# A change to a kernel

A Trainium2 kernel in raw Bass. Each change is traced through the code before it is run; then its result is given, and at the end why.

## The inputs

From the reference program:

~~~python
D_MODEL = 1024
BATCH = 1
SEQ = 256
DEPTH = 1
HEAD_DIM = 64
A_GROUPS = 4
A_WIDTH = A_GROUPS * HEAD_DIM
CHUNK = 128
B_HEADS = 6
B_WIDTH = B_HEADS * HEAD_DIM
DIL_PAIRS = ((128, 1), (512, 4), (2048, 16))
C_HEADS_PER_GROUP = 2
C_GROUPS = len(DIL_PAIRS)
C_HEADS = C_GROUPS * C_HEADS_PER_GROUP
C_WIDTH = C_HEADS * HEAD_DIM
C_DILATIONS = tuple(d for (w, d) in DIL_PAIRS for _ in range(C_HEADS_PER_GROUP))
N_OFFSETS = DIL_PAIRS[0][0] // DIL_PAIRS[0][1] + 1
MIX_WIDTH = A_WIDTH + B_WIDTH + C_WIDTH
IN_WIDTH = 2 * A_WIDTH + 3 * B_WIDTH + 3 * C_WIDTH
Q_BLOCK = 128
D_FF = 2816
CONV_WIDTH = 3
ROPE_THETA = 10000.0
EPS = 1e-6
N_MOD = 6
DEPTH_2 = 2
GRID_W = 64
N_HEADS = 16
N_KV_HEADS = 4
HEAD_DIM_2 = D_MODEL // N_HEADS
GROUP = N_HEADS // N_KV_HEADS
ATTN_QKV = N_HEADS * HEAD_DIM_2 + 2 * N_KV_HEADS * HEAD_DIM_2
GLA_HEADS = 4
GLA_DK = D_MODEL // 2 // GLA_HEADS
GLA_DV = D_MODEL // GLA_HEADS
GLA_QK = GLA_HEADS * GLA_DK
GLA_V = GLA_HEADS * GLA_DV
def setup_inputs(seed=0):
    out = dict(first_inputs(seed))
    for name, value in second_inputs(seed + 1).items():
        if name != "x":
            out[name + "_2"] = value
    return out
def setup_inputs(seed=0):
    import zlib
    import numpy as np
    out = dict(_drawn_inputs(seed))
    spreads = {}
    factors = {'g_sgu': 3.627,
     'conv_b': 2.971,
     'attn_q_norm_2': 8.0,
     'attn_k_norm_2': 6.744,
     'gla_b_gate_2': 3.091,
     'gla_out_norm_2': 3.114}
    for name, (base, spread) in spreads.items():
        noise = np.random.default_rng([zlib.crc32(name.encode()), seed]).standard_normal(out[name].shape)
        drawn = base * np.exp(spread * noise) if base else spread * noise
        out[name] = __import__('jax').numpy.asarray(drawn.astype(out[name].dtype))
    for name, factor in factors.items():
        out[name] = (out[name] * factor).astype(out[name].dtype)
    return out
~~~

## The kernel

This version passes the check below. Parts that the changes do not touch are left out, as marked.

~~~python
from contextlib import ExitStack
import numpy as np
import concourse.bass as bass
from concourse import mybir
ALU = mybir.AluOpType
ACT = mybir.ActivationFunctionType
AX = mybir.AxisListType
F32 = mybir.dt.float32
F32R = mybir.dt.float32r
P = 128
D = 1024
S = 256
KT = D // P
TT = S // P
HD = 64
EPS = 1e-6
D_FF = 2816
FF_STEPS = D_FF // S
MLP_STEPS = 4 * D // S
GLA_IN = 3104
CHUNK = KT * S
# ... lines 22 to 27 stand in the diff
IN_COLS = [1664, 1920, 2176, 512, 768, 1024, 0, 256, 1280, (1536, 2432), 2560]
IN_U, IN_V = 6, 7
# ... lines 30 to 36 stand in the diff
CONST_AT, CONST_COLS = {}, 0
for _name, _w in CONST_W.items():
    CONST_AT[_name] = (CONST_COLS, _w)
    CONST_COLS += _w
FIRST_CONST = CONST_AT["tail"][0]
ROWS = [
    {"c": 8},
    {"b_ada": 48, "g_mix": 8, "g_ffn": 8, "g_final": 8, "g_sgu": 2},
    {"norm_mix": 16, "norm_mlp": 16, "b_gate": 8, "out_norm": 2, "q_norm": 1, "k_norm": 1},
# ... lines 46 to 53 left out
def constants():
    f = np.float32
    r = np.arange(P)
    k, q = r[:, None], r[None, :]
    t = np.arange(S)
    out = {}
    out["ident"] = (k == q)
    out["ones"] = np.ones((P, P))
    out["tail"] = -(k >= q).astype(f)
    out["tail_all"] = -np.ones((P, P))
    out["before"] = (k < q)
    win = []
    for dil in (1, 4, 16):
        for qb, width in ((0, P), (1, S)):
            back = (qb * P + r)[:, None] - np.arange(width)[None, :]
            ok = (back >= 0) & (back % dil == 0) & (back <= 128 * dil)
            win.append(np.where(ok, 0.0, -1e30))
    out["window"] = np.concatenate(win, 1)
    out["upto"] = (k <= q)
    for name, w in (("rope_swap", 32), ("axial_swap", 16)):
        low = (q % (2 * w)) < w
        out[name] = np.where(low & (k == q + w), -1.0, 0.0) + np.where(~low & (k == q - w), 1.0, 0.0)
    inv = (f(10000.0) ** (-np.arange(0, 32, 2, dtype=f) / f(32))).astype(f)
    pos = np.where((r % 64 < 32)[:, None], (t // 64)[None, :], (t % 64)[None, :]).astype(f)
    ang = pos * inv[r % 16][:, None]
    out["axial_cos"], out["axial_sin"] = np.cos(ang), np.sin(ang)
    out["head_mean"] = (k // HD == q // HD) / HD
    out["head_pick"] = (r[:, None] // HD == np.arange(2)[None, :]) / HD
    out["after"], out["twice"] = np.tile(k > q, (1, TT)), np.tile(1.0 + (k == q), (1, TT))
    out["scan_fwd"] = np.broadcast_to(t % P != 0, (P, S))
    out["scan_bwd"] = np.broadcast_to(t % P != P - 1, (P, S))
# ... lines 85 to 90 stand in the diff
    ada = [("ada", p, q) for p in range(2, 5) for q in range(4)]
    s = [("ada", p, q) for p in (1, 0) for q in range(4)]
    for n in range(11):
        s.append(("in", n))
        s += [ada.pop(0)] if n > 0 else []
    s += [("out", 0), ("out", 1), ("ada", 4, 2), ("out", 2), ("ada", 4, 3), ("ada", 5, 0), ("out", 3),
          ("ada", 5, 1), ("gate", 0), ("ada", 5, 2), ("val", 0), ("ada", 5, 3)]
    for i in range(1, FF_STEPS + 1):
# ... lines 99 to 110 left out
STREAM = weight_stream()
LOAD_OF = {key: n for n, key in enumerate(STREAM)}
SPLITS = [key for key in STREAM if key[0] != "ada"]
SPLIT_OF = {key: n for n, key in enumerate(SPLITS)}
def schedule():
    ada = [("ada", p, q) for p in range(2, 5) for q in range(4)]
    s = [("setup",), ("ada", 1, 0), ("ada", 1, 1), ("turn_x",), ("rows", 1), ("ada", 1, 2), ("ada", 1, 3),
         ("ada", 0, 0), ("root", 0), ("mod", 1), ("ada", 0, 1), ("ada", 0, 2), ("ada", 0, 3), ("mod", 0),
         ("gains", 0), ("scaled", 0), ("angles",)]
    extra = {1: [("rope", 0), ("rope", 1)], 2: [("rope", 2), ("rope", 3)], 3: [("rope", 4), ("rope", 5), ("w_sp",)],
             4: [("win_a", 0), ("win_a", 1), ("rows", 2), ("rows", 3), ("rows", 4)],
             5: [("win_a", 2)],
             6: [("win_a", 3), ("stick_a", 0), ("stick_a", 1)],
             7: [("win_a", 4), ("v_norm",), ("stick_b", 0), ("stick_b", 1), ("stick_a", 2)],
             8: [("win_a", 5), ("stick_a", 3), ("stick_b", 2)],
             9: [("win_b",), ("stick_a", 4), ("gate_mix",), ("stick_b", 3), ("stick_a", 5)],
             10: [("win_c", 0), ("win_c", 1), ("split", 1, 0), ("split", 1, 1), ("stick_b", 4), ("stick_b", 5),
                  ("stick_c", 0), ("win_c", 2), ("win_c", 3), ("win_d", 0), ("stick_c", 1), ("split", 1, 2),
                  ("win_c", 4), ("win_c", 5), ("win_d", 1), ("split", 1, 3), ("stick_c", 2), ("mod", 3),
                  ("win_d", 2), ("split", 1, 4), ("split", 1, 5), ("split", 1, 6), ("split", 1, 7)]}
    extra[5].append(("mod", 2))
    for n in range(11):
        s.append(("in", n))
        s += [ada.pop(0)] if n > 0 else []
        s += extra.get(n, [])
    s += [("gains", 1), ("ada", 4, 2), ("project", "out", 0), ("ada", 4, 3), ("ada", 5, 0), ("project", "out", 1),
          ("ada", 5, 1), ("project", "out", 2), ("mod", 4), ("ada", 5, 2), ("project", "out", 3), ("gains", 2)]
    s += [("root", 1), ("scaled", 1), ("ada", 5, 3)]
    for i in range(FF_STEPS + 1):
        s += [("ff_up", i)] if i < FF_STEPS else []
        s += [("mod", 5), ("gains", 3)] if i == 1 else []
        s += [("down", "down", i - 1)] if i > 0 else []
    s += [("add_down", "down"), ("unscaled", 3)] + [("squares", 2, n) for n in range(4)] + [("tree", 2)]
# ... lines 144 to 155 left out
    s += [("split_lo", 4, 6), ("att_o", 15), ("att_c", 7), ("split", 4, 7)]
# ... lines 157 to 194 left out
def build(nc, a, out, known):
    marks, banks, counts, sems = {}, {}, {}, {}
    ctx = ExitStack()
    with ctx:
        def sb(name, shape, dt=F32):
            return ctx.enter_context(nc.sbuf_tensor(name, shape, dt))
        def sem(name):
            if name not in sems:
                sems[name] = ctx.enter_context(nc.semaphore(name))
            return sems[name]
        def mark(name, *event, by=1):
            counts[name] = counts.get(name, 0) + by
            assert (name, *event) not in marks, (name, event)
            marks[(name, *event)] = (name, counts[name])
            return sem(name), by
# ... lines 210 to 212 left out
        def at(*event):
            name, value = (event[0], 1) if known is None else known[0][event]
            return sem(name), value
        raw = sb("raw", [P, RAW_SLOTS, CHUNK])
        w_hi = sb("w_hi", [P, SPLIT_SLOTS, CHUNK], F32R)
        w_lo = sb("w_lo", [P, SPLIT_SLOTS, CHUNK], F32R)
        const = sb("const", [P, CONST_COLS])
        rows = sb("rows", [P, len(ROWS), P])
# ... lines 221 to 227 stand in the diff
        h_lo = sb("h_lo", [P, KT, S], F32R)
        y_t = sb("y_t", [P, KT, S])
        rstd = sb("rstd", [P, S])
        a_hi = sb("a_hi", [P, 4, S], F32R)
        a_lo = sb("a_lo", [P, 4, S], F32R)
        work = sb("work", [P, 8, S])
        arena = sb("arena", [P, 48 * S])
        rstd_x = sb("rstd_x", [P, S])
        r_col = sb("r_col", [P, TT])
        q_mean = sb("q_mean", [P, TT, 16])
        gain_qkv = sb("gain_qkv", [P, KT])
        pos_i = sb("pos_i", [P, S], mybir.dt.int32)
        small = sb("small", [P, P])
        psum = [ctx.enter_context(nc.psum_tensor(f"psum{b}", [P, 512], F32)) for b in range(8)]
        def norm_gain(i):
            return {3: gain_qkv[:, :], 4: col("norm_mlp", 0, KT), 5: col("norm_mix", KT, KT),
                    6: col("norm_mlp", KT, KT)}[i]
        def cst(name):
            o, w = CONST_AT[name]
            return const[:, o:o + w]
        def col(name, i=0, n=1):
            return cols[:, COL_AT[name] + i:COL_AT[name] + i + n]
        def area(first, n):
# ... lines 251 to 257 stand in the diff
        def take(pe, *job):
            b = ring["set"][ring["n"] % len(ring["set"])]
            ring["n"] += 1
            if b in ring["last"]:
                pe.wait_ge(*evacuated(*ring["last"][b]))
            ring["last"][b] = job
            banks[job] = b
            return psum[b]
        def bank(*job):
            return psum[0 if known is None else known[1][job]]
# ... lines 268 to 275 left out
        def stick(h):
            if h < 4:
                return arena[:, 21 * S + h * SP3:21 * S + (h + 1) * SP3]
            return work[:, 6 * (h - 4):6 * (h - 4) + 2, :].rearrange("p n s -> p (n s)")[:, 0:SP3]
        def win_p(h):
            return arena[:, 36 * S + h * SP3:36 * S + (h + 1) * SP3]
        def win_pt(h):
            return arena[:, 27 * S + h * SP3:27 * S + (h + 1) * SP3]
# ... lines 284 to 299 left out
        def wview(buf, slot, kt):
            return buf[:, slot, :].rearrange("p (k c) -> p k c", k=kt)
        def halved(buf, slot, key):
            return wview(buf, slot, KT)[:, :, 0:P] if key == ("gla", 0) else buf[:, slot, :]
        def landed(n):
            return at(f"raw_landed{n % RAW_SLOTS}", n)
        block = ctx.enter_context(nc.Block())
        @block.sync
        def _(sp):
# ... lines 309 to 335 left out
            def load_rows(j):
                at_row = 0
                for name, n in ROWS[j].items():
                    if name in ("q_norm", "k_norm"):
                        g = a[f"attn_{name}_2"]
                        for e in range(2):
                            sp.dma_start(rows[at_row:at_row + 1, j, e * HD:(e + 1) * HD], g)\
                                .then_inc(*mark(f"rows{j}_landed", name, e, by=16))
                    else:
# ... lines 345 to 353 left out
                        sp.dma_start(rows[at_row:at_row + n, j, :], v)\
                            .then_inc(*mark(f"rows{j}_landed", name, by=16))
                    at_row += n
            def load_rest():
                sp.dma_start(const[:, FIRST_CONST:], a["const"][:, FIRST_CONST:])\
                    .then_inc(*mark("more_const_landed", 0, by=16))
                sp.dma_start(w_sp_r, a["w_sp"][0].rearrange("g t s -> t g s")).then_inc(*mark("w_sp_landed", 0, by=16))
            def load_b_sp():
                for g in range(4):
                    sp.dma_start(b_sp_b[64 * (g % 2):64 * (g % 2) + 64, g // 2, :],
                                 a["b_sp"][0, g:g + 1, :].broadcast_to([64, P])).then_inc(*mark("b_sp_landed", g, by=16))
# ... lines 365 to 369 left out
            for n, key in enumerate(STREAM):
                if n in between:
                    between[n]()
                if n >= RAW_SLOTS:
                    old = STREAM[n - RAW_SLOTS]
                    if old[0] == "ada":
                        sp.wait_ge(*at("ada_added", *old[1:]))
# ... lines 377 to 380 left out
                for j, (c0, src) in enumerate(parts):
                    dst = wview(raw, slot, kt)[:, :, c0:c0 + src.shape[2]]
                    event = (n,) if j == len(parts) - 1 else (n, "first part")
                    sp.dma_start(dst, src).then_inc(*mark(f"raw_landed{slot}", *event, by=16))
            for t in range(TT):
                for half in range(2):
                    r = slice(512 * half, 512 * half + 512)
                    sp.wait_ge(*at("y_rows", t, half))
                    sp.dma_start(out[0, t * P:(t + 1) * P, r], y_rows[:, t, r])\
                        .then_inc(*mark("out_landed", t, half, by=16))
            sp.wait_ge(*at("out_landed", TT - 1, 1))
        @block.gpsimd
        def _(pool):
            pool.memset(bqz, 0.0).then_inc(*mark("zeroed", 0))
            pool.memset(cqz, 0.0).then_inc(*mark("zeroed", 1))
            for n, key in enumerate(SPLITS):
                r = LOAD_OF[key]
                pool.wait_ge(*landed(r))
# ... lines 399 to 403 left out
        def _(act):
            done = {"hi": 0}
            def weights_upto(n):
                while done["hi"] <= min(n, len(SPLITS) - 1):
                    m = done["hi"]
                    r = LOAD_OF[SPLITS[m]]
                    act.wait_ge(*landed(r))
                    if m >= SPLIT_SLOTS:
                        act.wait_ge(*at("chunk_used", m - SPLIT_SLOTS))
                    act.activation(halved(w_hi, m % SPLIT_SLOTS, SPLITS[m]), halved(raw, r % RAW_SLOTS, SPLITS[m]),
                                   ACT.Copy).then_inc(*mark("w_hi", m))
# ... lines 415 to 417 left out
            def high(idx, k, src, func=ACT.Copy, **kw):
                if k == 0 and idx > 0:
                    act.wait_ge(*at("chunk_used", SPLIT_OF[LAST_USE[idx - 1]]))
                act.activation(h_hi[:, k, :], src, func, **kw).then_inc(*mark("high", idx, k))
            def split(idx, k):
# ... lines 423 to 432 left out
            def total(i):
                act.wait_ge(*at("job", "sum", i))
                dst = rstd_x if i == 3 else rstd
                act.activation(dst[:, :], bank("sum", i)[:, 0:S], ACT.Sqrt, scale=1.0 / D, bias=cst("eps"))\
                    .then_inc(*mark("act_read", "sum", i))
            def copy(job, dst, func=ACT.Copy, **kw):
                act.wait_ge(*at("job", *job))
                act.activation(dst, bank(*job)[:, 0:S], func, **kw).then_inc(*mark("act_read", *job))
            def setup():
# ... lines 442 to 449 stand in the diff
                    act.activation(x_t[:, 2 * j:2 * j + 2, :], bank("x", j)[:, :].rearrange("p (k s) -> p k s", k=2),
                                   ACT.Copy).then_inc(*mark("act_read", "x", j))
                    for k in (2 * j, 2 * j + 1):
                        same(("x_new", 0, k), ("act_read", "x", j))
            def angles():
                for j in range(2):
                    act.wait_ge(*at("angle", j))
                    act.activation(angle[:, j, :], angle[:, 2 + j, :], ACT.Sin).then_inc(*mark("sine", j))
            def root(i):
# ... lines 459 to 463 left out
                copy(("sum", i), rstd[:, :], ACT.Sqrt, scale=1.0 / D, bias=cst("eps"))
            def scaled(i):
                if i == 0:
                    weights_upto(1)
                for k in range(KT):
                    act.wait_ge(*at("normed", i, k))
                    high(SET_OF_NORM[i], k, y_t[:, k, :], ACT.Identity, bias=mod[:, 24 * i + k:24 * i + k + 1])
            def take_in(n):
                ahead(("in", n))
                for m in range(2):
# ... lines 474 to 477 left out
                    elif n == IN_U:
                        act.wait_ge(*at("job", "w_sp", 0))
# ... lines 480 to 482 left out
                    elif n < 6 and t - 6 < 3:
# ... lines 484 to 487 left out
                        act.activation(bqz[64:128, 2 * (t - 6) + 1, :], bank(*job)[64:128, 0:S], ACT.Copy,
                                       scale=0.125).then_inc(*mark("act_read", *job))
# ... lines 490 to 497 left out
            def stick_a(h):
# ... lines 499 to 501 left out
                act.activation(stick(h), bank("stick", h)[:, 0:SP3], ACT.Abs).then_inc(*mark("stick_act", h, 0))
# ... lines 503 to 505 left out
                act.activation(stick(h), stick(h), ACT.Ln, bias=cst("one")).then_inc(*mark("stick_act", h, 2))
            def stick_b(h):
                act.wait_ge(*at("stick_tail", h))
                act.activation(stick(h), bank("stick", h)[:, 0:SP3], ACT.Exp).then_inc(*mark("act_read", "stick", h))
# ... lines 510 to 518 left out
            def win_c(h):
                act.wait_ge(*at("job", "win_t", h))
                act.activation(win_pt(h), bank("win_t", h)[:, 0:SP3], ACT.Copy).then_inc(*mark("act_read", "win_t", h))
# ... lines 522 to 525 left out
            def add_down(*key):
                act.preload_act_table_set("sqrt_and_others")
            def ff_up(i):
# ... lines 529 to 537 left out
                for f in range(2):
# ... lines 539 to 545 left out
                    act.activation(ff_s[:, f, :], ff_g[:, f, :], ACT.Silu).then_inc(*mark("ff_silu", i, f))
# ... lines 547 to 556 left out
            def q_a(t):
# ... lines 558 to 566 left out
                act.activation(q_sq[:, t % 2, :], bank(*job)[:, 0:S], ACT.Square).then_inc(*mark("act_read", *job))
# ... lines 568 to 571 left out
            def k_b(t):
                act.wait_ge(*at("job", "k_mean", t))
                act.activation(k_rms[:, t, :], bank("k_mean", t)[:, 0:S], ACT.Sqrt, bias=cst("eps"))\
                    .then_inc(*mark("act_read", "k_mean", t))
# ... lines 576 to 589 left out
            def att_a(h):
# ... lines 591 to 593 left out
                for q in range(TT):
                    c = 8 * (h % 3) + q
                    act.activation(att_p[:, h % 3, q, :], bank("att", h)[:, q * S:(q + 1) * S], ACT.Exp,
                                   scale=q_mean[:, q, h:h + 1], bias=small[:, c + 2:c + 3],
                                   accum_out=small[:, c + 4:c + 5])\
                        .then_inc(*(mark("act_read", "att", h) if q else mark("att_exp", h)))
            def att_b(h):
# ... lines 601 to 603 left out
                act.activation(att_pt[:, h % 2, :, :], bank("att_t", h)[:, :].rearrange("p (k s) -> p k s", k=TT),
                               ACT.Copy).then_inc(*mark("act_read", "att_t", h))
# ... lines 606 to 623 left out
            def gla_in(n):
                for m in range(2):
# ... lines 626 to 628 left out
                    elif n >= 9:
                        act.wait_ge(*at("dve_read", "gla", n, m))
                        j = 2 * (n - 9) + m
                        act.activation(gr[:, j, :], gr[:, j, :], ACT.Silu).then_inc(*mark("gla_gate", j))
            def gate(h):
# ... lines 634 to 636 left out
                for n in range(2):
                    act.activation(work[:, n, :], bank("logit", h)[:, n * S:(n + 1) * S], ACT.Abs,
                                   bias=col("b_gate", 4 * n + h)).then_inc(*mark("gate_abs", h, n))
# ... lines 640 to 644 left out
                act.activation(work[:, 0:2, :], work[:, 0:2, :], ACT.Ln, bias=cst("one")).then_inc(*mark("gate_ln", h))
# ... lines 646 to 651 left out
            def mix(h):
# ... lines 653 to 655 left out
                act.activation(pair[:, h % 2, :, :], bank("pair_fwd", h)[:, :].rearrange("p (t s) -> p t s", t=TT),
                               ACT.Copy).then_inc(*mark("act_read", "pair_fwd", h))
# ... lines 658 to 664 left out
            def head_root(h):
                act.wait_ge(*at("job", "gla_sum", h))
                act.activation(work[:, h, :], bank("gla_sum", h)[:, 0:S], ACT.Sqrt, scale=1.0 / S, bias=cst("eps"))\
                    .then_inc(*mark("act_read", "gla_sum", h))
            def finish():
                for half in range(2):
                    for t in range(TT):
                        act.wait_ge(*at("job", "turned", t, half))
                        act.activation(work[:, 4 * t + 2 * half:4 * t + 2 * half + 2, :],
                                       bank("turned", t, half)[:, :].rearrange("p (n s) -> p n s", n=2), ACT.Square,
                                       accum_out=small[:, 64 + 2 * half + t:65 + 2 * half + t])\
                            .then_inc(*mark("last_square", t, half))
# ... lines 677 to 683 stand in the diff
                     "project": project, "ff_up": ff_up, "down": down, "qkv": qkv, "q_a": q_a,
                     "k_a": k_a, "k_b": k_b, "k_c": k_c, "q_scale": q_scale, "att_a": att_a, "att_b": att_b,
                     "mlp_up": mlp_up, "mlp_act": mlp_act, "gla": gla, "gla_in": gla_in, "gate": gate, "mix": mix,
                     "mixed": mixed, "head_root": head_root, "finish": finish}
            for step in schedule():
                if step[0] in steps:
                    steps[step[0]](*step[1:])
        @block.vector
        def _(dve):
            def split(idx, k):
# ... lines 694 to 702 left out
            def tree(i):
                for j, n in enumerate((4, 2, 1)):
                    dve.wait_ge(*(at("square", i, KT - 1) if j == 0 else at("tree", i, j - 1)))
                    dve.tensor_tensor(work[:, 0:n, :], work[:, 0:n, :], work[:, n:2 * n, :], ALU.add)\
                        .then_inc(*mark("tree", i, j))
            def total(i):
                dve.wait_ge(*at("act_read", "sum", i))
# ... lines 710 to 723 left out
            def columns(j):
                dve.wait_ge(*at("job", "rows", j))
                o = COL_AT[next(iter(ROWS[j]))]
                n = sum(ROWS[j].values())
                dve.tensor_copy(cols[:, o:o + n], bank("rows", j)[:, 0:n]).then_inc(*mark("dve_read", "rows", j))
                same(("cols", j), ("dve_read", "rows", j))
            def setup():
                columns(0)
            def angles():
# ... lines 733 to 736 left out
                dve.tensor_scalar(angle[:, 4, :], angle[:, 0, :], cst("inv_freq"), None, ALU.mult)\
                    .then_inc(*mark("reduce", 1))
                dve.wait_ge(*at("reduce", 1))
                dve.tensor_scalar(angle[:, 5, :], angle[:, 4, :], float(1 / (2 * np.pi)), MAGIC, ALU.mult, ALU.add)\
                    .then_inc(*mark("reduce", 2))
                dve.wait_ge(*at("reduce", 2))
                dve.tensor_scalar(angle[:, 5, :], angle[:, 5, :], -MAGIC, None, ALU.add).then_inc(*mark("reduce", 3))
                for j, part in enumerate(TWO_PI):
                    dve.wait_ge(*at("reduce", 3 + j))
                    dve.scalar_tensor_tensor(out=angle[:, 4, :], in0=angle[:, 5, :], scalar=-part,
                                             in1=angle[:, 4, :], op0=ALU.mult, op1=ALU.add)\
# ... lines 748 to 751 left out
                dve.scalar_tensor_tensor(out=angle[:, 3, :], in0=angle[:, 4, :], scalar=-1.0, in1=angle[:, 4, :],
                                         op0=ALU.mult, op1=ALU.max).then_inc(*mark("reduce", 7))
                dve.wait_ge(*at("reduce", 7))
                dve.tensor_scalar(angle[:, 3, :], angle[:, 3, :], -1.0, float(np.pi / 2), ALU.mult, ALU.add)\
                    .then_inc(*mark("angle", 1))
            def mask_w_sp():
                dve.wait_ge(*at("more_const_landed", 0))
                for g in range(4):
# ... lines 760 to 785 stand in the diff
                    dve.wait_ge(*at("dve_read", "mod", 0))
                    dve.scalar_tensor_tensor(out=gain[:, 0, :], in0=mod[:, 8:16], scalar=1.0, in1=col("g_mix", 0, KT),
                                             op0=ALU.add, op1=ALU.mult).then_inc(*mark("gains", 0))
                elif n == 1:
                    dve.wait_ge(*at("dve_read", "mod", 2))
                    dve.tensor_scalar(gain[:, 2, :], mod[:, 16:24], 1.0, None, ALU.add).then_inc(*mark("gains", 1))
                elif n == 2:
                    dve.wait_ge(*at("dve_read", "mod", 4))
                    dve.scalar_tensor_tensor(out=gain[:, 1, :], in0=mod[:, 32:40], scalar=1.0,
                                             in1=col("g_ffn", 0, KT), op0=ALU.add, op1=ALU.mult)\
                        .then_inc(*mark("gains", 2))
                else:
                    dve.wait_ge(*at("dve_read", "mod", 5))
                    dve.tensor_scalar(gain[:, 3, :], mod[:, 40:48], 1.0, None, ALU.add).then_inc(*mark("gains", 3))
                    dve.wait_ge(*at("gains", 3))
            def root(i):
                dve.wait_ge(*at("act_read", "sum", i))
                dve.reciprocal(rstd[:, :], rstd[:, :]).then_inc(*mark("rstd", i))
            def scaled(i):
                dve.wait_ge(*at("rstd", i))
                dve.wait_ge(*at("gains", 2 * i))
                for k in range(KT + 1):
# ... lines 808 to 811 left out
                    if k > 0:
                        m = 24 * i + k - 1
                        dve.wait_ge(*at("high", SET_OF_NORM[i], k - 1))
                        dve.scalar_tensor_tensor(out=h_lo[:, k - 1, :], in0=y_t[:, k - 1, :], scalar=mod[:, m:m + 1],
                                                 in1=h_hi[:, k - 1, :].bitcast(F32), op0=ALU.add, op1=ALU.subtract)\
                            .then_inc(*mark("low", SET_OF_NORM[i], k - 1))
            def rope(t):
                dve.wait_ge(*at("job", "rope", t))
# ... lines 820 to 826 left out
                dve.tensor_tensor(work[:, 1, :], bank("rope", t)[:, 0:S], angle[:, 0, :], ALU.mult)\
                    .then_inc(*mark("dve_read", "rope", t))
                dve.wait_ge(*at("dve_read", "rope", t))
# ... lines 830 to 838 left out
            def v_norm():
                dve.wait_ge(*at("act_read", "in", IN_V, 1))
# ... lines 841 to 852 left out
            def gate_mix():
                dve.wait_ge(*at("b_sp_landed", 3))
                for m in range(2):
                    dve.wait_ge(*at("job", "gated", m))
                    if m == 0:
                        dve.wait_ge(*at("low", 0, KT - 1))
                        dve.wait_ge(*at("act_read", "in", IN_U, 1))
                    dve.scalar_tensor_tensor(out=blocks3(work[:, 4 + m, :]), in0=blocks3(bank("gated", m)[:, 0:S]),
                                             scalar=col("g_sgu", m),
                                             in1=b_sp_b[:, m:m + 1, :].broadcast_to([P, TT, P]),
                                             op0=ALU.mult, op1=ALU.add).then_inc(*mark("dve_read", "gated", m))
# ... lines 864 to 868 left out
            def before():
                return cst("before").rearrange("p (o c) -> p o c", o=1).broadcast_to([P, 2, P])
            def stick_a(h):
                dve.wait_ge(*at("stick_act", h, 2))
                dve.scalar_tensor_tensor(out=stick(h), in0=bank("stick", h)[:, 0:SP3], scalar=0.0, in1=stick(h),
                                         op0=ALU.max, op1=ALU.add).then_inc(*mark("stick_soft", h))
                dve.wait_ge(*at("stick_soft", h))
                dve.tensor_tensor(diag(stick(h)), diag(stick(h)), before(), ALU.mult).then_inc(*mark("stick_masked", h))
            def stick_b(h):
                dve.wait_ge(*at("act_read", "stick", h))
# ... lines 879 to 926 left out
            def project(kind, n):
                i = NEXT_NORM[kind]
                for m in range(2):
                    k = 2 * n + m
                    dve.wait_ge(*at("job", kind, n, m))
                    if kind == "out":
                        if k == 0:
                            dve.wait_ge(*at("gains", 1))
# ... lines 935 to 972 left out
            def mlp_act(layer, i):
                if (layer, i) == (0, 1):
                    dve.memset(ada[96:128, 0, :], 0.0).then_inc(*mark("w_gate_zero", 0))
# ... lines 976 to 991 left out
            def add_down(*key):
# ... lines 993 to 1013 left out
            def turn(src, job, b):
                dve.tensor_tensor(turned[:, b, :], src, cst("axial_cos"), ALU.mult).then_inc(*mark("turn_cos", *job))
# ... lines 1016 to 1029 left out
            def k_b(t):
                dve.wait_ge(*at("act_read", "k_mean", t))
# ... lines 1032 to 1056 left out
            def att_a(h):
                o = 8 * (h % 3)
                dve.wait_ge(*at("job", "att", h))
                if h >= 3:
                    dve.wait_ge(*at("act_read", "att", h - 3))
# ... lines 1062 to 1066 left out
            def att_scale(h):
                o = 8 * (h % 3)
                dve.wait_ge(*at("act_read", "att", h))
# ... lines 1070 to 1096 left out
            def gate(h):
# ... lines 1098 to 1111 left out
                dve.tensor_tensor_scan(work[:, 5, ::-1], cst("scan_bwd")[:, ::-1], work[:, 3, ::-1], 0.0,
                                       ALU.mult, ALU.add).then_inc(*mark("gate_sum", h, 1))
# ... lines 1114 to 1140 left out
            def mix(h):
                dst = pair[:, h % 2, :, :].rearrange("p t s -> p (t s)").rearrange("p (n c) -> p n c", c=P)[:, 0:4:3, :]
                dve.wait_ge(*at("act_read", "pair_fwd", h))
                dve.wait_ge(*at("job", "pair_bwd", h))
                dve.copy_predicated(dst, blocks3(cst("after").bitcast(mybir.dt.uint32)),
                                    blocks3(bank("pair_bwd", h)[:, 0:S])).then_inc(*mark("dve_read", "pair_bwd", h))
                dve.wait_ge(*at("dve_read", "pair_bwd", h))
                dve.tensor_tensor(dst, dst, blocks3(cst("twice")), ALU.mult).then_inc(*mark("paired", h))
            def mixed(h):
                for m in range(2):
                    dve.wait_ge(*at("gla_square", h, m))
                    dve.tensor_scalar(y_t[:, 2 * h + m, :], bank("gla_o", h, m)[:, 0:S], col("out_norm", m), None,
                                      ALU.mult).then_inc(*mark("dve_read", "gla_o", h, m))
            def head_norm(h):
                dve.wait_ge(*at("act_read", "gla_sum", h))
# ... lines 1156 to 1165 left out
            def finish():
                dve.wait_ge(*at("last_square", TT - 1, 1))
                dve.tensor_tensor(small[:, 68:70], small[:, 64:66], small[:, 66:68], ALU.add)\
                    .then_inc(*mark("last_sum", 0))
                dve.wait_ge(*at("last_root", 0))
                dve.reciprocal(small[:, 72:74], small[:, 70:72]).then_inc(*mark("last_rstd", 0))
                dve.wait_ge(*at("last_rstd", 0))
                dve.wait_ge(*at("g_last_landed", 0))
                dve.wait_ge(*at("w_lo", len(SPLITS) - 1))
                for t in range(TT):
                    for half in range(2):
                        r = slice(512 * half, 512 * half + 512)
# ... lines 1178 to 1185 stand in the diff
                     "project": project, "ff_up": ff_up, "mlp_act": mlp_act, "add_down": add_down, "q_b": q_b,
                     "k_a": k_a, "k_b": k_b, "k_c": k_c, "q_scale": q_scale, "att_a": att_a, "att_scale": att_scale,
                     "att_c": att_c, "gla_in": gla_in, "gate": gate, "keys": keys, "mix": mix,
                     "mixed": mixed, "head_norm": head_norm, "head_gate": head_gate, "finish": finish}
            for step in schedule():
                if step[0] in steps:
                    steps[step[0]](*step[1:])
        @block.tensor
        def _(pe):
            seen = set()
            def operand(idx, k):
                if (idx, k) not in seen:
                    seen.add((idx, k))
# ... lines 1199 to 1205 left out
            def three(dst, lhs, rhs, start, stop):
                pe.matmul(dst, lhs[0], rhs[0], start=start, stop=False, skip_group_check=True)
                pe.matmul(dst, lhs[0], rhs[1], start=False, stop=False, skip_group_check=True)
                return pe.matmul(dst, lhs[1], rhs[0], start=False, stop=stop, skip_group_check=True)
            def feature_tile(idx, key, m, width=S):
                slot = weights(key)
                dst = take(pe, *key, m)[:, 0:S]
                for k in range(KT):
                    operand(idx, k)
                    w = [wview(b, slot, KT)[:, k, m * P:m * P + P] for b in (w_hi, w_lo)]
# ... lines 1216 to 1226 left out
            def project_chunk(idx, key, tile=feature_tile, n=2):
                if key in FIRST_USE and tile is feature_tile and n == 2:
                    slot = weights(key)
                    dst = [take(pe, *key, m)[:, 0:S] for m in range(n)]
                    for k in range(KT):
                        operand(idx, k)
                        for m in range(n):
                            w = [wview(b, slot, KT)[:, k, m * P:m * P + P] for b in (w_hi, w_lo)]
# ... lines 1235 to 1241 left out
            def turn_rows(j):
                n = sum(ROWS[j].values())
                last = list(ROWS[j])[-1]
                pe.wait_ge(*(at(f"rows{j}_landed", last, 1) if last == "k_norm" else at(f"rows{j}_landed", last)))
                pe.transpose(take(pe, "rows", j)[:, 0:n], rows[0:n, j, :], cst("ident")[0:n, 0:n])\
                    .then_inc(*mark("job", "rows", j))
            def setup():
                pe.wait_ge(*at("const_landed", 0))
                turn_rows(0)
            def turn_x():
                pe.wait_ge(*at("x_landed", 0))
                for j in range(4):
                    dst = take(pe, "x", j)
                    for kk in range(2):
                        for t in range(TT):
                            k = 2 * j + kk
                            ins = pe.transpose(dst[:, kk * S + t * P:kk * S + t * P + P],
                                               x_rows[:, t, k * P:k * P + P], cst("ident"))
                    ins.then_inc(*mark("job", "x", j))
            def turn_w_sp():
                pe.wait_ge(*at("w_sp_landed", 0))
                dst = take(pe, "w_sp", 0)
# ... lines 1264 to 1274 stand in the diff
                dst = take(pe, "sum", i)[:, 0:S]
                for k in range(KT):
                    pe.wait_ge(*at("square", i, k))
                    ins = pe.matmul(dst, cst("ones"), work[:, k, :], start=(k == 0), stop=(k == KT - 1))
                ins.then_inc(*mark("job", "sum", i))
            def take_in(n):
                project_chunk(0, ("in", n), token_tile if n >= IN_V else feature_tile)
            def rope(t):
                pe.wait_ge(*at("act_read", "in", t // 2, t % 2))
                pe.matmul(take(pe, "rope", t)[:, 0:S], cst("rope_swap"), cqk[:, t, :], start=True, stop=True)\
                    .then_inc(*mark("job", "rope", t))
            def gate_mix():
                pe.wait_ge(*at("v_normed", 0))
                pe.wait_ge(*at("dve_read", "w_sp", 0))
                for m in range(2):
                    dst = take(pe, "gated", m)
                    for g in range(2):
                        for t in range(TT):
                            f = (2 * m + g) * HD
                            ins = pe.matmul(dst[64 * g:64 * g + 64, t * P:t * P + P], v_nrm[:, t, f:f + HD],
                                            w_sp_t[:, 2 * m + g, :], start=True, stop=True, skip_group_check=True)
                    ins.then_inc(*mark("job", "gated", m))
            def stick_a(h):
                pe.wait_ge(*at("act_read", "in", 5, 1))
                dst = take(pe, "stick", h)
                k = bk_t[:, h // 2, :]
                pe.matmul(dst[:, 0:S], k[:, 0:P], bqz[:, h, :], start=True, stop=False, skip_group_check=True)
                pe.matmul(dst[:, S:SP3], k[:, P:S], bqz[:, h, P:S], start=False, stop=False, skip_group_check=True)\
                    .then_inc(*mark("job", "stick", h))
            def stick_b(h):
                pe.wait_ge(*at("stick_masked", h))
                s, dst = stick(h), bank("stick", h)
                pe.matmul(dst[:, 0:S], cst("tail"), s[:, 0:S], start=False, stop=False, skip_group_check=True)
                pe.matmul(dst[:, P:S], cst("tail_all"), s[:, S:SP3], start=False, stop=False, skip_group_check=True)
                pe.matmul(dst[:, S:SP3], cst("tail"), s[:, S:SP3], start=False, stop=True, skip_group_check=True)\
                    .then_inc(*mark("stick_tail", h))
            def values_out(dst, h, column, prob):
                o = 64 * (h % 2)
                pe.matmul(dst[o:o + 64, 0:S], vals[:, 0, column:column + HD], prob[:, 0:S], start=True, stop=False,
                          skip_group_check=True)
                return pe.matmul(dst[o:o + 64, P:S], vals[:, 1, column:column + HD], prob[:, S:SP3], start=False,
                                 stop=True, skip_group_check=True)
            def stick_c(m):
                dst = take(pe, "stick_o", m)
                for h in (2 * m, 2 * m + 1):
                    pe.wait_ge(*at("stick_weight", h))
                    pe.wait_ge(*at("act_read", "in", 10, 1))
                    ins = values_out(dst, h, h * HD, stick(h))
                ins.then_inc(*mark("job", "stick_o", m))
            def win_a(h):
# ... lines 1325 to 1327 left out
                pe.matmul(dst[:, 0:P], cqz[:, h, 0:P], ck_t[:, h // 2, 0:P], start=True, stop=True,
                          skip_group_check=True)
                pe.matmul(dst[:, P:SP3], cqz[:, h, P:S], ck_t[:, h // 2, :], start=True, stop=True,
                          skip_group_check=True).then_inc(*mark("job", "win", h))
            def win_c(h):
# ... lines 1333 to 1337 left out
            def win_d(m):
                dst = take(pe, "win_o", m)
                for h in (2 * m, 2 * m + 1):
                    pe.wait_ge(*at("act_read", "win_t", h))
# ... lines 1342 to 1354 left out
            def down(*key):
                i = key[-1]
                last = i == (FF_STEPS if key[0] == "down" else MLP_STEPS) - 1
# ... lines 1358 to 1360 left out
                for k in range(KT):
                    b = 4 + k // 2
                    if i == 0 and k % 2 == 0 and b in ring["last"]:
                        pe.wait_ge(*evacuated(*ring["last"][b]))
# ... lines 1365 to 1375 left out
            def add_down(*key):
# ... lines 1377 to 1385 left out
            def r_cols(i):
                pe.wait_ge(*(at("rstd_both", 3) if i == 3 else at("rstd", i)))
                dst, src = take(pe, "r_cols", i), (rstd_x if i == 3 else rstd)
# ... lines 1389 to 1392 left out
            def q_b(t):
                dst = take(pe, "axial", t)
                pe.wait_ge(*at("act_read", "qkv", Q_CHUNK[t], t % 2))
                pe.matmul(dst[:, 0:S], cst("axial_swap"), qx[:, t % 4, :], start=True, stop=True,
                          skip_group_check=True)
# ... lines 1398 to 1426 left out
            def att_o(h):
                pe.wait_ge(*at("act_read", "att_t", h))
# ... lines 1429 to 1454 left out
            def mix(h):
                pe.wait_ge(*at("across", h, 1, 1))
                fwd = take(pe, "pair_fwd", h)
                for c, k, q in ((0, ke[:, h, 0, 0:P], qe[:, h, 0, 0:P]), (1, gk[:, h, 0:P], gq[:, h, 0:P]),
                                (2, gk[:, h, P:S], gq[:, h, P:S]), (3, ke[:, h, 0, P:S], qe[:, h, 0, P:S])):
                    ins = pe.matmul(fwd[:, c * P:c * P + P], k, q, start=True, stop=True, skip_group_check=True)
                ins.then_inc(*mark("job", "pair_fwd", h))
                bwd = take(pe, "pair_bwd", h)
                for t in range(TT):
                    ins = pe.matmul(bwd[:, t * P:t * P + P], ke[:, h, 1, t * P:t * P + P],
                                    qe[:, h, 1, t * P:t * P + P], start=True, stop=True, skip_group_check=True)
                ins.then_inc(*mark("job", "pair_bwd", h))
            def mixed(h):
                pe.wait_ge(*at("paired", h))
                pe.wait_ge(*at("act_read", "gla", 8, 1))
# ... lines 1470 to 1475 left out
            def head_sum(h):
                dst = take(pe, "gla_sum", h)[:, 0:S]
                for m in range(2):
                    pe.wait_ge(*at("gla_square", h, m))
                    ins = pe.matmul(dst, cst("ones"), gla_sq[:, 2 * (h % 2) + m, :], start=(m == 0), stop=(m == 1))
                ins.then_inc(*mark("job", "gla_sum", h))
            def finish():
                for half in range(2):
                    for t in range(TT):
                        dst = take(pe, "turned", t, half)
                        for n in range(4):
                            k = 4 * half + n
# ... lines 1488 to 1494 stand in the diff
                     "mlp_up": mlp_up, "down": down, "add_down": add_down, "qkv": qkv, "q_b": q_b, "k_b": k_b,
                     "k_c": k_c, "total": total, "r_cols": r_cols, "att_a": att_a, "att_b": att_b, "att_o": att_o,
                     "gla": gla, "logit": logit, "mix": mix, "mixed": mixed, "head_sum": head_sum,
                     "finish": finish}
            for step in schedule():
                if step[0] in steps:
                    steps[step[0]](*step[1:])
    return marks, banks
_INS = ['x', 'c', 'positions', 'w_ada', 'b_ada', 'g_mix', 'w_in', 'g_sgu', 'w_sp', 'b_sp', 'w_out', 'g_ffn', 'w_up',
# ... lines 1504 to 1506 left out
def kernel(**inputs):
    import concourse.bacc as _bacc
    from concourse.bass_utils import run_bass_kernel_spmd as _run
    arrays = {f"in_{name}_dram": np.ascontiguousarray(inputs[name]) for name in _INS}
# ... lines 1511 to 1520 left out
~~~

## The check

Each version is built for the chip and then run in the instruction-level simulator with its race detector on. The run must end, and the outputs must be finite and agree with the reference within bounds. A version can fail by a data race, a semaphore race, a deadlock, NaN or inf, wrong values, a read of memory that it has not written, or a refusal by the build. The simulator fills memory that was never written with NaN and refuses most reads of bytes that still belong to an earlier tile.

## Change 1, to the kernel above

~~~diff
--- before.py
+++ after.py
@@ -22,6 +22,7 @@
 RAW_SLOTS = 4
 SPLIT_SLOTS = 3
 SP3 = 3 * P
+ADA_BANK = 7
 MAGIC = 12582912.0
 TWO_PI = (6.28125, 0.0019350051879882812, 3.0199159819e-07)
 PI_BELOW = 3.1415925
@@ -30,7 +31,7 @@
 QKV = [0, 1, 2, 4, 5, 3]
 GLA = [12, 0, 1, 2, 3, 4, 5, 6, 7, 8, 9, 10, 11]
 CONST_W = {
-    "ident": P, "ones": P, "inv_freq": 1, "eps": 1, "one": 1, "tail": P, "tail_all": P, "before": P, "window": 3 * SP3, "upto": P,
+    "ident": P, "ones": P, "inv_freq": 1, "eps": 1, "one": 1, "ada_pick": 2, "tail": P, "tail_all": P, "before": P, "window": 3 * SP3, "upto": P,
     "rope_swap": P, "axial_swap": P, "axial_cos": S, "axial_sin": S, "head_mean": P,
     "head_pick": 2, "after": S, "twice": S, "scan_fwd": S, "scan_bwd": S,
 }
@@ -85,6 +86,7 @@
     inv = (f(10000.0) ** (-np.arange(0, HD, 2, dtype=f) / f(HD))).astype(f)
     out["inv_freq"] = inv[r % 32][:, None]
     out["eps"] = np.full((P, 1), EPS)
+    out["ada_pick"] = (r[:, None] % 64 == 32 * np.arange(2)[None, :])
     out["one"] = np.ones((P, 1))
     return np.ascontiguousarray(np.concatenate([np.asarray(out[n], f) for n in CONST_W], 1))
 def weight_stream():
@@ -221,7 +223,7 @@
         cols = sb("cols", [P, N_COLS])
         mod = sb("mod", [P, 48])
         gain = sb("gain", [P, 4, KT])
-        c_act = sb("c_act", [P, KT])
+        c_rep = sb("c_rep", [P, KT, 32])
         ada = sb("ada", [P, 2, D])
         x_t = sb("x_t", [P, KT, S])
         h_hi = sb("h_hi", [P, KT, S], F32R)
@@ -251,7 +253,7 @@
             return arena[:, first * S:(first + n) * S].rearrange("p (n s) -> p n s", s=S)
         def blocks3(ap):
             return ap.rearrange("p (n c) -> p n c", c=P)
-        ring = {"n": 0, "last": {}, "set": range(8)}
+        ring = {"n": 0, "last": {}, "set": range(ADA_BANK)}
         def evacuated(*job):
             name = "act_read" if known is not None and ("act_read", *job) in known[0] else "dve_read"
             return at(name, *job)
@@ -442,8 +444,15 @@
                 act.dma_start(x_rows, a["x"][0].rearrange("(t p) c -> p t c", p=P)).then_inc(*mark("x_landed", 0, by=16))
                 act.dma_start(pos_i[:, :], a["positions"].broadcast_to([P, S])).then_inc(*mark("pos_landed", 0, by=16))
                 act.wait_ge(*at("cols", 0))
-                act.activation(c_act[:, :], col("c", 0, KT), ACT.Silu).then_inc(*mark("c_act", 0))
+                act.activation(c_rep[:, :, :], col("c", 0, KT).rearrange("p (k o) -> p k o", o=1).broadcast_to([P, KT, 32]),
+                               ACT.Silu).then_inc(*mark("c_act", 0))
                 act.preload_act_table_set("sqrt_and_others")
+            def ada_sums(p, q):
+                if q == 3:
+                    act.wait_ge(*at("ada_added", p, 3))
+                    if p != 1 and p != 0:
+                        act.wait_ge(*at("job", "mod", p - 2))
+                    act.activation(ada[:, p % 2, 0:512], bank("ada", p)[:, :], ACT.Copy).then_inc(*mark("act_read", "ada", p))
             def turn_x():
                 for j in range(4):
                     act.wait_ge(*at("job", "x", j))
@@ -677,7 +686,7 @@
                 act.wait_ge(*at("last_sum", 0))
                 act.activation(small[:, 70:72], small[:, 68:70], ACT.Sqrt, scale=1.0 / D, bias=cst("eps"))\
                     .then_inc(*mark("last_root", 0))
-            steps = {"setup": setup, "turn_x": turn_x, "angles": angles, "add_down": add_down, "root": root, "scaled": scaled,
+            steps = {"setup": setup, "ada": ada_sums, "turn_x": turn_x, "angles": angles, "add_down": add_down, "root": root, "scaled": scaled,
                      "split": split, "split_hi": split, "unscaled": unscaled,
                      "squares": squares, "total": total, "in": take_in, "v_norm": v_norm,
                      "stick_a": stick_a, "stick_b": stick_b, "win_a": win_a, "win_b": win_b, "win_c": win_c,
@@ -760,26 +769,11 @@
                     dve.wait_ge(*at("job", "w_sp", 0))
                     dve.tensor_tensor(w_sp_t[:, g, :], bank("w_sp", 0)[:, g * P:(g + 1) * P], cst("upto"), ALU.mult)\
                         .then_inc(*(mark("dve_read", "w_sp", 0) if g == 3 else mark("w_sp_masked", g)))
-            def ada_step(p, q):
-                r = LOAD_OF[("ada", p, q)]
-                dve.wait_ge(*landed(r))
-                if q == 0:
-                    dve.wait_ge(*at("c_act", 0))
-                    if p >= 2:
-                        dve.wait_ge(*at("job", "mod", p - 2))
-                for kk in range(2):
-                    k = 2 * q + kk
-                    src = wview(raw, r % RAW_SLOTS, 2)[:, kk, :]
-                    if k == 0:
-                        ins = dve.tensor_scalar(ada[:, p % 2, :], src, c_act[:, 0:1], None, ALU.mult)
-                    else:
-                        dve.wait_ge(*(at("ada_added", p, q - 1) if kk == 0 else at("ada_half", p, q)))
-                        ins = dve.scalar_tensor_tensor(out=ada[:, p % 2, :], in0=src, scalar=c_act[:, k:k + 1],
-                                                       in1=ada[:, p % 2, :], op0=ALU.mult, op1=ALU.add)
-                    ins.then_inc(*(mark("ada_added", p, q) if kk else mark("ada_half", p, q)))
             def modulation(p):
                 dve.wait_ge(*at("job", "mod", p))
-                dve.tensor_tensor(mod[:, KT * p:KT * p + KT], bank("mod", p)[:, 0:KT], col("b_ada", KT * p, KT),
+                dve.tensor_tensor(mod[:, KT * p:KT * p + KT].rearrange("p (h b) -> p b h", h=2),
+                                  bank("mod", p)[:, 0:KT].rearrange("p (b h) -> p b h", h=2),
+                                  col("b_ada", KT * p, KT).rearrange("p (h b) -> p b h", h=2),
                                   ALU.add).then_inc(*mark("dve_read", "mod", p))
             def gains(n):
                 if n == 0:
@@ -1178,8 +1172,7 @@
                         dve.scalar_tensor_tensor(out=y_rows[:, t, r], in0=bank("turned", t, half)[:, :],
                                                  scalar=small[:, 72 + t:73 + t], in1=g_last[:, r],
                                                  op0=ALU.mult, op1=ALU.mult).then_inc(*mark("y_rows", t, half))
-            steps = {"setup": setup, "rows": columns, "angles": angles, "w_sp": mask_w_sp, "ada": ada_step,
-                     "mod": modulation, "gains": gains, "root": root, "scaled": scaled, "rope": rope,
+            steps = {"setup": setup, "rows": columns, "angles": angles, "w_sp": mask_w_sp, "mod": modulation, "gains": gains, "root": root, "scaled": scaled, "rope": rope,
                      "v_norm": v_norm, "gate_mix": gate_mix, "stick_a": stick_a, "stick_b": stick_b,
                      "stick_c": stick_c, "win_a": win_a, "win_b": win_b, "win_d": win_d, "split": split, "split_lo": split,
                      "unscaled": unscaled, "tree": tree, "total": total, "rescale": rescale, "r_cols": r_cols,
@@ -1264,11 +1257,28 @@
                 for g in range(4):
                     ins = pe.transpose(dst[:, g * P:(g + 1) * P], w_sp_r[:, g, :], cst("ident"))
                 ins.then_inc(*mark("job", "w_sp", 0))
+            def ada_step(p, q):
+                r = LOAD_OF[("ada", p, q)]
+                dst = psum[ADA_BANK]
+                if q == 0:
+                    if ADA_BANK in ring["last"]:
+                        pe.wait_ge(*evacuated(*ring["last"][ADA_BANK]))
+                    ring["last"][ADA_BANK] = ("ada", p)
+                    banks[("ada", p)] = ADA_BANK
+                    pe.wait_ge(*at("c_act", 0))
+                pe.wait_ge(*landed(r))
+                src = wview(raw, r % RAW_SLOTS, 2)
+                for kk in range(2):
+                    for half in range(2):
+                        g = 32 * (2 * kk + half)
+                        ins = pe.matmul(dst[g:g + 32, :], c_rep[:, 2 * q + kk, :], src[:, kk, 512 * half:512 * half + 512],
+                                        start=(q == 0), stop=(q == 3), skip_group_check=True)
+                ins.then_inc(*mark("ada_added", p, q))
             def modulation(p):
-                pe.wait_ge(*at("ada_added", p, 3))
+                pe.wait_ge(*at("act_read", "ada", p))
                 dst = take(pe, "mod", p)
-                for k in range(KT):
-                    ins = pe.matmul(dst[:, k:k + 1], ada[:, p % 2, k * P:(k + 1) * P], cst("ones")[:, 0:1],
+                for b in range(4):
+                    ins = pe.matmul(dst[:, 2 * b:2 * b + 2], ada[:, p % 2, b * P:(b + 1) * P], cst("ada_pick"),
                                     start=True, stop=True)
                 ins.then_inc(*mark("job", "mod", p))
             def root(i):
@@ -1488,7 +1498,8 @@
                             pe.wait_ge(*at("x_new", 7, k))
                             ins = pe.transpose(dst[:, n * P:n * P + P], x_t[:, k, t * P:t * P + P], cst("ident"))
                         ins.then_inc(*mark("job", "turned", t, half))
-            steps = {"setup": setup, "rows": turn_rows, "turn_x": turn_x, "w_sp": turn_w_sp, "mod": modulation,
+            steps = {"setup": setup, "rows": turn_rows, "turn_x": turn_x, "w_sp": turn_w_sp, "ada": ada_step,
+                     "mod": modulation,
                      "root": root, "in": take_in, "rope": rope,
                      "gate_mix": gate_mix, "stick_a": stick_a, "stick_b": stick_b, "stick_c": stick_c,
                      "win_a": win_a, "win_c": win_c, "win_d": win_d, "project": project, "ff_up": ff_up,
~~~

### Trace

1. The diff in order.
- Constant `ADA_BANK = 7`.
- `CONST_W` gains `ada_pick`, width 2, before `tail`; `constants()` fills it.
- `c_act [P, KT]` becomes `c_rep [P, KT, 32]`.
- `ring["set"]` goes from `range(8)` to `range(ADA_BANK)`.
- ACT `setup` writes `c_rep` through a broadcast; a new ACT `ada_sums` copies PSUM bank 7 to `ada[:, p % 2, 0:512]`.
- DVE loses `ada_step`; its `modulation` writes `mod` in a permuted order.
- PE gains `ada_step` on bank 7, which marks `ada_added`; PE `modulation` uses `ada_pick`.
- The step tables of ACT, DVE and PE follow.

2. Constants. `ada_pick` stands before `tail`, and `FIRST_CONST` is the offset of `tail`, so the new columns belong to the early part. The early constant load itself is in left-out lines. PE `setup` waits `const_landed` before everything else. The value is 1 at rows 0 and 64 in column 0, and at rows 32 and 96 in column 1.

3. `c_rep`. The input is `[P, KT, 1]` broadcast to `[P, KT, 32]`, and the output has the same shape. It is written once under mark `c_act`; PE waits `at("c_act", 0)` at each `q == 0`. SBUF grows by 8*32*4 - 32 = 992 bytes plus 8 bytes of constants per partition. The total cannot be formed from the printed lines, and the growth is small.

4. PE `ada_step` arithmetic. For q=0, kk=0, half=0: g=0, `c_rep[:, 0, :]` (K=128, M=32) against `src[:, 0, 0:512]`, output `dst[0:32, :]`, 512 fp32 = one bank. kk=1, half=1 gives g=96. For q=3, kk=1 uses k=7. Does `start=(q == 0)` four times in one bank clear a neighbour's bits? The Trainium skill's PSUM page says the zero region is the bank times the quadrants written. Each g is its own quadrant, so the four groups are independent. All four use row tile 0 with K=128, so no different row tiles meet in one bank.

5. PE `modulation`. For b=3: `ada[:, p % 2, 384:512]` by `ada_pick` gives columns 6:8. Column 2b+half is the sum over the two kk rows at feature 512*half + 128*b + m, that is k = 4*half + b. DVE reads "(b h)" from the bank and writes "(h b)" into `mod`, so position 4h + b receives it. The bias uses the same view. Values are right.

6. Waits that left with the DVE block. `landed(r)` is now on PE. `job mod p-2` before overwriting `ada` is now in `ada_sums`; for p=2 it waits on mod 0, which precedes ada 2 on PE. The raw slot is freed by `ada_added`, marked on the last of four matmuls, and MATMULs complete in program order. Bank 7 for the next p waits `act_read ada`. That order closes. The later memset `ada[96:128, 0, :]` on DVE follows DVE's own wait on `job mod 4`, so the PE read is ordered before it.

7. `down` uses banks 4 to 7. At i=0 it waits for `ring["last"][b]`; for bank 7 that is `("ada", 5)`, whose `act_read` comes from `ada_sums(5, 3)`, before `ff_up 0` in the schedule. No conflict shows.

8. The ring. `take` picks `ring["set"][n % 7]` and waits for the last job's evacuation. Is there a job whose evacuation needs a later PE instruction? Yes: `stick`. `stick_a(h)` takes a bank; `act_read stick h` is marked only in ACT `stick_b(h)` after `act.wait_ge(*at("stick_tail", h))`, and `stick_tail` is incremented by PE `stick_b(h)`. So fewer than seven takes may follow `stick_a(h)` before PE reaches `stick_b(h)`.

9. Takes by hand.
- h=0: stick 1, in 7 (2), win_a 4: four takes, fine.
- h=2: in 8 (2), win_a 5, stick 3: four, fine.
- h=3: in 9 (2), stick 4, gated (2): five, fine.
- h=4: gated 0, gated 1, (stick_b 3 takes none), stick 5, in 10 m=0, in 10 m=1, win_t 0, win_t 1: seven.
- Only then, after the `split` steps that PE does not have, comes `stick_b 4`.

10. Absolute numbers, counting from 0:

| Takes | Indices |
|---|---|
| rows 0 | 0 |
| x | 1-4 |
| rows 1 | 5 |
| sum 0 | 6 |
| mod 1, mod 0 | 7, 8 |
| in 0, in 1 | 9-12 |
| rope 0, 1 | 13, 14 |
| in 2 | 15, 16 |
| rope 2, 3 | 17, 18 |
| in 3 | 19, 20 |
| rope 4, 5 | 21, 22 |
| w_sp | 23 |
| in 4 | 24, 25 |
| win 0, 1 | 26, 27 |
| rows 2-4 | 28-30 |
| in 5 | 31, 32 |
| win 2 | 33 |
| mod 2 | 34 |
| in 6 | 35, 36 |
| win 3 | 37 |
| stick 0, 1 | 38, 39 |
| in 7 | 40, 41 |
| win 4 | 42 |
| stick 2 | 43 |
| in 8 | 44, 45 |
| win 5 | 46 |
| stick 3 | 47 |
| in 9 | 48, 49 |
| stick 4 | 50 |
| gated | 51, 52 |
| stick 5 | 53 |
| in 10 | 54, 55 |
| win_t 0, 1 | 56, 57 |

50 % 7 = 1 and 57 % 7 = 1. With eight banks they were 2 and 1, and the next take on stick 4's bank would have been 58, `stick_o 0`, after `stick_b 4`.

11. The cycle. At `win_c(1)` PE waits `evacuated("stick", 4)`. The name `("act_read", "stick", 4)` exists, so the value is the ACT count at that Exp. ACT stops in `win_c(1)` at `job` win_t 1, ahead of `stick_b(4)` and its wait for `stick_tail 4`. PE would raise that job only past the take in `win_c(1)`, and `stick_tail 4` only after `win_c(1)`. The `act_read` count cannot reach the value otherwise, since only ACT raises it, in program order. The take lines of `win_a`, `win_c` and `token_tile` are left out, but each has its own job with its own bank (`win`, `win_t`, `in` with m = 0 and 1), read through `bank(...)`.

12. Weighing. The modulation arithmetic, quadrants and buffer hand-overs hold. The shrunken ring closes a wait cycle between PE and ACT that depends on no timing: `win_t 1` needs the bank of `stick 4` before PE can finish `stick 4`. The forecast is a hang before the input phase ends. The remaining doubt is the left-out take lines.

Verdict before the run: it deadlocks (chance of passing: 5 in 100).

### Result

The version failed with a data race.

~~~text
RaceCondition: Single-core race (core 0)
READ(cols) without proper synchronization with prior op WRITE(cols) which is DVE instruction #2, but this READ is only synchronized with DVE instructions through #1.
Prior Instruction I-2407 : DVE TensorCopy wait:S[job]>=6 out=[dt.float32@cols_set+8:[[302, 128], [1, 74]]] in=[dt.float32@psum5_set:[[512, 128], [1, 74]]]  update:S[dve_read]++1
Current Instruction I-2411 : DVE TensorTensor wait:S[job]>=8 out=[dt.float32@mod_set+8:[[48, 128], [1, 4], [4, 2]]] in=[dt.float32@psum0_set:[[512, 128], [1, 8]], dt.float32@cols_set+16:[[302, 128], [1, 4], [4, 2]]] op=AluOpType.add  update:S[dve_read]++1
~~~

## Trying a fix

I-2407 is the DVE copy in `columns(1)`: it waits `job` 6 (rows 0, four x, rows 1) and writes 74 columns, the sum of `ROWS[1]`. I-2411 is `modulation(1)`, which waits `job` 8 and reads `b_ada` there. Its waits reach DVE only through #1, `columns(0)`, by way of `c_act`. Before the change, `ada_added` came from DVE instructions after that copy, so PE's `mod` job carried its completion back; moving `ada_step` to PE cut this. The read needs `dve_read` for rows 1. `gains` then inherits it through `dve_read mod`. Trace steps 8 to 11 name a separate fault: `win_c(1)`, seventh take after stick 4, blocks `stick_b(4)`. It must follow `stick_b(4)`.

~~~diff
--- before.py
+++ after.py
@@ -127,5 +127,5 @@
              8: [("win_a", 5), ("stick_a", 3), ("stick_b", 2)],
              9: [("win_b",), ("stick_a", 4), ("gate_mix",), ("stick_b", 3), ("stick_a", 5)],
-             10: [("win_c", 0), ("win_c", 1), ("split", 1, 0), ("split", 1, 1), ("stick_b", 4), ("stick_b", 5),
+             10: [("win_c", 0), ("split", 1, 0), ("split", 1, 1), ("stick_b", 4), ("win_c", 1), ("stick_b", 5),
                   ("stick_c", 0), ("win_c", 2), ("win_c", 3), ("win_d", 0), ("stick_c", 1), ("split", 1, 2),
                   ("win_c", 4), ("win_c", 5), ("win_d", 1), ("split", 1, 3), ("stick_c", 2), ("mod", 3),
@@ -771,4 +771,5 @@
                         .then_inc(*(mark("dve_read", "w_sp", 0) if g == 3 else mark("w_sp_masked", g)))
             def modulation(p):
+                dve.wait_ge(*at("dve_read", "rows", 1))
                 dve.wait_ge(*at("job", "mod", p))
                 dve.tensor_tensor(mod[:, KT * p:KT * p + KT].rearrange("p (h b) -> p b h", h=2),
~~~

The new wait counts the completed `columns(1)` copy, earlier in DVE order, so it cannot block. Only six takes, 51 to 56, now separate stick 4 from `stick_b(4)`; take 57 then waits for an Exp that ACT can reach. Stick 5 has four takes after it, and `win_d(0)` still follows `win_t` 1. The main risk is another DVE hand-over in left-out lines that leaned on the removed `ada_step` waits. Chance of passing: 77 in 100.

The patched version passed the check.

The run confirms that the race is gone and that nothing behind it fails; the patched version was not run on a chip. The patch cures the race. The new wait was not run without the reordering, so the pass does not prove the deadlock. "It must follow `stick_b(4)`" is too strong: delaying `("stick_a", 5)` past `stick_b(4)` also leaves six takes. Given up: `win_t` 1 running ahead of `stick_b(4)`.

## Why change 1 failed

The deciding rule comes from the message: a DVE read needs a wait or an explicit drain that covers its DVE writer. The Trainium skill's VectorE page agrees that DRAIN does not make this safe. Self-waits on `ada_added` and `ada_half` also covered the copy before. That page measured that one intervening DVE op removes the stale read; `root(0)` puts its reciprocal between, so likely only the checker objects to this read; not run on a chip.

The trace in hindsight. Step 6 went wrong. It promised the "Waits that left with the DVE block" but, of what the removed block waited for and marked, it listed only `landed(r)`, `job mod p-2` and the slot release. It left out `dve.wait_ge(*(at("ada_added", p, q - 1) if kk == 0 else at("ada_half", p, q)))`. It assumed that a wait inside a deleted computation protects only that computation. Step 5 inspected `col("b_ada", KT * p, KT)` for layout and never asked which wait covers its writer. `same(("cols", j), ("dve_read", "rows", j))` and the absence of a wait for `cols` 1 in `modulation` showed the gap.

The bank cycle in steps 8 to 11 recounts correctly if the left-out take lines of `win_a`, `win_c` and `token_tile` are as step 11 takes them, but no run showed it: the race stopped the first run, and the patched version moves `win_c` 1 behind `stick_b` 4. Step 12 ranked that later fault first because the earlier one had been missed. Its statement that the buffer hand-overs hold is false for `cols`.

To carry over. When a block of work moves to another engine, list every wait and mark removed with it, and for each later access that they may have ordered, on the same engine or another, find the wait that still covers the earlier access, including operands the block never touched, such as `cols`.
